# A change to a kernel

A Trainium2 kernel in Tile for eight cores. Each change is traced through the code before it is run; then its result is given, and at the end why.

## The inputs

From the reference program:

~~~python
D_MODEL = 2048
BATCH = 1
SEQ = 256
DEPTH = 1
PLE_DIM = 256
HGRN_HEADS = 8
HGRN_HEAD_DIM = 128
HGRN_WIDTH = HGRN_HEADS * HGRN_HEAD_DIM
HGRN_CHUNK = 64
MOBA_HEADS = 8
MOBA_HEAD_DIM = 128
MOBA_WIDTH = MOBA_HEADS * MOBA_HEAD_DIM
MOBA_BLOCK = 256
MOBA_TOPK = 3
MOBA_QBLOCK = 64
ROPE_THETA = 10000.0
N_GROUPS = 4
EXPERTS_PER_GROUP = 8
N_EXPERTS = N_GROUPS * EXPERTS_PER_GROUP
TOPK_IN_GROUP = 2
D_EXPERT = 512
MOE_ROW_BLOCK = 128
IN_COLS = 4 * HGRN_WIDTH + 3 * MOBA_WIDTH + 2 * D_MODEL
EPS = 1e-6
NEG_INF = -1e30
kernel_name = "hybrid_hgrn2_moba_hmoe_block"
_drawn_inputs = setup_float32
def setup_float32(seed: int = 0) -> dict:
    key = jax.random.key(0)
    ks = jax.random.split(key, 20)
    f32 = jnp.float32
    nrm = lambda k, shape, s: jax.random.normal(k, shape, f32) * s
    gain = lambda k, shape: 1.0 + 0.02 * jax.random.normal(k, shape, f32)
    return {
        "x": nrm(ks[0], (BATCH, SEQ, D_MODEL), 1.0),
        "p": nrm(ks[1], (DEPTH, BATCH, SEQ, PLE_DIM), 1.0),
        "norm_mix_g": gain(ks[2], (DEPTH, D_MODEL)),
        "w_in": nrm(ks[3], (DEPTH, D_MODEL, IN_COLS), D_MODEL ** -0.5),
        "hgrn_lb_raw": nrm(ks[4], (DEPTH + 1, HGRN_WIDTH), 0.5),
        "hgrn_norm_g": gain(ks[5], (DEPTH, HGRN_HEAD_DIM)),
        "w_up_hgrn": nrm(ks[6], (DEPTH, HGRN_WIDTH, D_MODEL), HGRN_WIDTH ** -0.5),
        "w_up_moba": nrm(ks[7], (DEPTH, MOBA_WIDTH, D_MODEL), MOBA_WIDTH ** -0.5),
        "w_out": nrm(ks[8], (DEPTH, D_MODEL, D_MODEL), D_MODEL ** -0.5),
        "norm_ffn_g": gain(ks[9], (DEPTH, D_MODEL)),
        "w_router_group": nrm(ks[10], (DEPTH, D_MODEL, N_GROUPS), D_MODEL ** -0.5),
        "w_router_expert": nrm(ks[11], (DEPTH, D_MODEL, N_EXPERTS), D_MODEL ** -0.5),
        "w_exp_gate": nrm(ks[12], (DEPTH, N_EXPERTS, D_MODEL, D_EXPERT), D_MODEL ** -0.5),
        "w_exp_up": nrm(ks[13], (DEPTH, N_EXPERTS, D_MODEL, D_EXPERT), D_MODEL ** -0.5),
        "w_exp_down": nrm(ks[14], (DEPTH, N_EXPERTS, D_EXPERT, D_MODEL), D_EXPERT ** -0.5),
        "norm_ple_g": gain(ks[15], (DEPTH, D_MODEL)),
        "w_ple_gate": nrm(ks[16], (DEPTH, D_MODEL, D_MODEL), D_MODEL ** -0.5),
        "w_ple_proj": nrm(ks[17], (DEPTH, PLE_DIM, D_MODEL), PLE_DIM ** -0.5),
        "norm_final_g": gain(ks[18], (D_MODEL,)),
    }
def setup_float32(seed=0):
    import zlib
    import numpy as np
    out = dict(_drawn_inputs(seed))
    spreads = {}
    factors = {'hgrn_norm_g': 3.319, 'norm_ple_g': 49.601, 'norm_final_g': 8.09, 'norm_ffn_g': 2.817}
    for name, (base, spread) in spreads.items():
        noise = np.random.default_rng([zlib.crc32(name.encode()), seed]).standard_normal(out[name].shape)
        drawn = base * np.exp(spread * noise) if base else spread * noise
        out[name] = __import__('jax').numpy.asarray(drawn.astype(out[name].dtype))
    for name, factor in factors.items():
        out[name] = (out[name] * factor).astype(out[name].dtype)
    return out
def setup_inputs():
    return {k: jnp.asarray(v).astype(jnp.bfloat16) for k, v in setup_float32(0).items()}
~~~

## The kernel

This version passes the check below. Parts that the changes do not touch are left out, as marked.

~~~python
import numpy as np
from contextlib import ExitStack
import concourse.bass as bass
import concourse.tile as tile
from concourse import mybir
from concourse.libnrt import PhysicalAddress, get_dma_mask_from_physical, logical_to_physical_core_id
BF = mybir.dt.bfloat16
H16 = mybir.dt.float16
F32 = mybir.dt.float32
U8 = mybir.dt.uint8
I8 = mybir.dt.int8
I32 = mybir.dt.int32
A = mybir.ActivationFunctionType
O = mybir.AluOpType
AX = mybir.AxisListType
ET = mybir.EngineType
ALL8 = ("core_a", "core_b", "hbm")
GROUPS = [list(range(8))]
EPS = 1e-6
RK = 2.5247633
RS = RK * RK / 256.0
D = 2048
STEP = 32
NLE = "natural_log_exp_and_others"
EXPSET = "exp_and_others"
# ... lines 26 to 42 left out
def _trig():
    inv = (10000.0 ** (-np.arange(64, dtype=np.float32) / np.float32(64))).astype(np.float32)
    ang = np.arange(256, dtype=np.float32)[None, :] * inv[:, None]
    return np.concatenate([np.cos(ang), np.sin(ang)], 1).astype(np.float16)
def kernel(tc, ins, outs):
    nc = tc.nc
    trig_d = nc.inline_tensor(_trig(), name="cst_trig")
    pid = nc.partition_id()
    V, S, G, T, SP = nc.vector, nc.scalar, nc.gpsimd, nc.tensor, nc.sync
    w_in = ins["w_in"][0]
    with ExitStack() as ctx:
# ... lines 54 to 57 left out
        def ps(shape, dt=F32):
            return pp.tile(shape, dt, name="ps", tag="ps")
        def sb(name, shape, dt=F32, tag=None, bufs=None):
            if tag is None:
                return mp.tile(shape, dt, name=name)
            return mp.tile(shape, dt, name=name, tag=tag, bufs=bufs or 1)
        def tmp(name, shape=(128, 256), dt=F32):
            return mp.tile(list(shape), dt, name=name, tag="t1", bufs=8)
        def big(name, tag, dt, pat, **kw):
            n = 4160 if dt in (BF, H16) else 2080
            t = mp.tile([128, n], dt, name=name, tag=tag)
            return t[:, 0:n - n // 65].rearrange(pat, **kw)
        dmas = []
        def wload(srcs, shape, sub=None, into=None, grain=512):
            t = wp.tile([128] + shape, BF, name="w", tag="w") if into is None else into
            dsts = [t[:]] if sub is None else sub(t)
            for d_, s_ in zip(dsts, srcs):
                n_ = d_.shape[1]
                m_ = max(1, n_ * d_.shape[2] // grain)
                for h_ in range(m_):
# ... lines 78 to 80 left out
                    if len(dmas) >= ahead:
                        tc.add_manual_dep(
                            i_.ins, dmas[-ahead].ins.name,
                            mybir.DependencyInfo(mybir.DependencyClass.Sync, mybir.DependencyReason.DATA),
                            reason="pace the weight stream",
                        )
                    dmas.append(i_)
            return t
        def allgather(stream, send, recv, pat="R p f -> S p R f", behind=None):
            with tc.collective(replica_groups=GROUPS, shared_outs=[recv], sems=1, stream=stream) as cc:
                (r,) = cc.sems
                inc = cc.remote_dma_broadcast_einops(recv, send, remote_sem=r, repeat=pat)
                if behind is not None:
                    tc.add_manual_dep(cc.last_trigger.ins, behind.ins.name,
                                      mybir.DependencyInfo(mybir.DependencyClass.NoSync, mybir.DependencyReason.SCHED_ONLY),
                                      reason="the smaller exchange first")
                cc.wait_inc(r, inc, acquire=[recv])
            return cc.last_trigger
        def alltoall(stream, send, recv):
            with tc.collective(replica_groups=GROUPS, shared_outs=[recv], sems=1, stream=stream) as cc:
                (r_,) = cc.sems
                inc = cc.remote_dma_broadcast_einops(recv, send, remote_sem=r_, rearrange="R p S f -> S p R f")
                cc.wait_inc(r_, inc, acquire=[recv])
        def to_rank0(stream, sends, recv, sums, sums_recv):
            with tc.collective(replica_groups=GROUPS, shared_outs=[recv[:, 0], recv[:, 1], *sums_recv], sems=6, stream=stream) as cc:
                def share(a):
                    inc = cc.remote_dma_broadcast_einops(sums_recv[a], sums[a], remote_sem=cc.sems[2 + a], local_sem=cc.sems[4 + a],
                                                         repeat="R p f -> S p R f")
                    cc.wait_inc(cc.sems[2 + a], inc, acquire=[sums_recv[a]])
                share(0)
                for arm in tc.SwitchCoreId([ET.Pool], n=256):
                    rank = arm.logical % 8
                    to = logical_to_physical_core_id(arm.logical - rank, arm.node_id_4, trn_type="TRN2")
                    pa, mask = PhysicalAddress.from_phys(to), get_dma_mask_from_physical(arm.pa.phys, to)
                    for a in range(2):
                        cc.remote_dma(recv[:, a, rank, :], sends[a], remote_sem=cc.sems[a], pid=pa.pnc, routing_id=pa.rid,
                                      dma_engine_mask=mask)
                        if rank == 0:
                            n = 0
                            for k in range(8):
                                src = logical_to_physical_core_id(arm.logical + k, arm.node_id_4, trn_type="TRN2")
                                n += bin(get_dma_mask_from_physical(src, to)).count("1")
                            cc.wait_inc(cc.sems[a], n, acquire=[recv[:, a]])
                share(1)
                for a in range(2):
                    cc.wait_inc(cc.sems[4 + a], nc.gpsimd.remote_dma_broadcast_local_sem_inc, acquire_for_writing=[sums[a]],
                                block_collective=True)
        def swap(stream, send, recv):
            with tc.collective(replica_groups=GROUPS, shared_outs=[recv], sems=1, stream=stream) as cc:
                (r,) = cc.sems
                for arm in tc.SwitchCoreId([ET.Pool], n=256):
                    rank = arm.logical % 8
                    to = logical_to_physical_core_id(arm.logical - rank + (rank ^ 1), arm.node_id_4, trn_type="TRN2")
                    pa, mask = PhysicalAddress.from_phys(to), get_dma_mask_from_physical(arm.pa.phys, to)
                    cc.remote_dma(recv, send, remote_sem=r, pid=pa.pnc, routing_id=pa.rid, dma_engine_mask=mask)
                    back = get_dma_mask_from_physical(to, arm.pa.phys)
                    cc.wait_inc(r, bin(back).count("1"), acquire=[recv])
        def kp(ap):
            return ap.rearrange("(k p) c -> p k c", p=128)
        ctx.enter_context(tc.manual_schedule(engines={ET.PE, ET.Activation, ET.DVE, ET.SP}))
        x_sb = big("x_sb", "B0", BF, "p (a d) -> p a d", a=2)
        xs = ins["x"][0].rearrange("(a p) d -> p a d", p=128)
        for a in range(2):
            SP.dma_start(out=x_sb[:, a, :], in_=xs[:, a, :])
        rows = sb("rows", [19, 128], BF)
        S.dma_start(out=rows[0:16, :], in_=ins["norm_mix_g"][0].rearrange("(k p) -> k p", p=128))
        SP.dma_start(out=rows[16:17, :], in_=ins["hgrn_norm_g"][:, :])
        SP.dma_start(out=rows[17:19, :], in_=ins["hgrn_lb_raw"][:, :])
# ... lines 149 to 151 left out
        V.tensor_scalar(out=identb_[:], in0=diff[:], scalar1=0.0, scalar2=None, op0=O.is_equal)
        V.tensor_scalar(out=trib_[:], in0=diff[:], scalar1=0.0, scalar2=None, op0=O.is_gt)
# ... lines 154 to 158 left out
        V.tensor_copy(out=iota_[:], in_=tcol[:, 0:32])
        iotab = iota_[:]
        slot_i32 = sb("slot_i32", [128, 1], I32)
        V.tensor_scalar(out=slot_i32[:], in0=srow[:, 0:1], scalar1=31, scalar2=None, op0=O.bitwise_and)
        slot_i = sb("slot_i", [128, 1])
        V.tensor_copy(out=slot_i[:], in_=slot_i32[:])
        xbits = sb("xbits", [128, 128], I32, tag="t1", bufs=8)
        V.tensor_tensor(out=xbits[:], in0=srow[:], in1=tcol[:], op=O.bitwise_xor)
        xf = sb("xf", [128, 128], tag="t1", bufs=8)
        V.tensor_mul(out=xf[:], in0=xbits[:], in1=trib)
        V.tensor_scalar(out=xbits[:], in0=xf[:].bitcast(I32), scalar1=23, scalar2=None, op0=O.logical_shift_right)
        cstm = sb("cstm", [128, 8, 128], U8)
        V.tensor_copy(out=cstm[:, 0, :], in_=identb)
# ... lines 172 to 174 left out
        V.tensor_scalar(out=neg[:], in0=diff[:], scalar1=-64.0, scalar2=None, op0=O.is_equal)
        V.scalar_tensor_tensor(out=rotb, in0=diff[:], scalar=64.0, in1=neg[:], op0=O.is_equal, op1=O.subtract)
        own_, oth_, pair_ = pid % 2, (pid + 1) % 2, (pid // 2) * 256
        def pair_cols(base):
            return [wload([kp(w_in[kk * 1024:(kk + 1) * 1024, bass.ds(pair_ + base, 256)])], [8, 256], grain=1024) for kk in range(2)]
# ... lines 180 to 186 left out
        for nm, base in (("a", 7168), ("b", 9216)):
            for kk in range(2):
                w_g[nm, kk] = wload([kp(w_in[kk * 1024:(kk + 1) * 1024, bass.ds(pid * 256 + base, 256)])], [8, 256], grain=1024)
        w_uh = wload([kp(ins["w_up_hgrn"][0])], [8, 256])
        w_um = wload([kp(ins["w_up_moba"][0])], [8, 256])
# ... lines 192 to 201 left out
        G.tensor_copy(out=identf[:], in_=identb)
        identh = sb("identh", [128, 128], H16)
        G.tensor_copy(out=identh[:], in_=identb)
        ehot_ = sb("ehot", [128, 4], BF)
        G.affine_select(out=ehot_[:], in_=onesb[:, 0:4], pattern=[[-32, 4]], compare_op=O.is_ge, fill=0.0, base=0, channel_multiplier=1)
        G.affine_select(out=ehot_[:], in_=ehot_[:], pattern=[[32, 4]], compare_op=O.is_ge, fill=0.0, base=31, channel_multiplier=-1)
        ehot = ehot_[:]
        twice = sb("twice", [64, 2, 64], H16)
        G.tensor_copy(out=twice[:], in_=identb[0:64, 0:64].unsqueeze(1).to_broadcast([64, 2, 64]))
        causal = sb("causal", [128, 128])
        G.tensor_scalar(out=causal[:], in0=trib, scalar1=-1e30, scalar2=None, op0=O.mult)
# ... lines 213 to 217 left out
        S.activation(out=jk[0][:], in_=x_sb[:, 0, :], func=A.Square, accum_out=ss0[:, 0:1])
# ... lines 219 to 221 left out
        V.tensor_copy(out=par[:], in_=pr[:])
        g_mix, g_hn, lbr = par[:, 0:16], par[:, 16:17], par[:, 17:19]
        V.scalar_tensor_tensor(out=jk[1][:], in0=x_sb[:, 1, :], scalar=1.0, in1=x_sb[:, 1, :], op0=O.mult, op1=O.mult,
                               accum_out=ss0[:, 1:2])
# ... lines 226 to 238 left out
        V.tensor_sub(out=th[:], in0=lbr[:, 0:1], in1=lbr[:, 1:2])
        V.tensor_scalar(out=th[:], in0=th[:], scalar1=-80.0, scalar2=None, op0=O.max)
# ... lines 241 to 256 left out
        S.dma_start(out=rows2[0:2, :], in_=ins["norm_ple_g"][0].rearrange("(k p) -> k p", p=128))
        S.dma_start(out=rows2[2:4, :], in_=ins["norm_ffn_g"][0].rearrange("(k p) -> k p", p=128))
        gffn_b = sb("gffn_b", [128, 256], BF)
        grow = sb("grow", [1, 512], BF)
        S.dma_start(out=grow[:, 0:256], in_=ins["norm_ffn_g"][:, :])
        S.dma_start(out=grow[:, 256:512], in_=ins["norm_final_g"][:].rearrange("(a d) -> a d", a=1))
        S.dma_start(out=wr_b[:, :, 0:4], in_=kp(ins["w_router_group"][0]))
        S.dma_start(out=wr_b[:, :, 4:36], in_=kp(ins["w_router_expert"][0]))
        xo = sb("xo", [128, 2, 256], BF)
        G.tensor_copy(out=xo[:], in_=x_sb[:, :, bass.ds(pid * 256, 256)])
        S.preload_act_table_set(EXPSET)
        lb = sb("lb", [128, 1])
        V.tensor_scalar(out=lb[:], in0=th[:], scalar1=1.0, scalar2=None, op0=O.add)
        V.reciprocal(out=lb[:], in_=lb[:])
        hA = sb("hA", [128, 1])
        V.tensor_scalar(out=hA[:], in0=lb[:], scalar1=-0.5, scalar2=0.5, op0=O.mult, op1=O.add)
        hB = sb("hB", [128, 1])
        V.tensor_scalar(out=hB[:], in0=lb[:], scalar1=0.5, scalar2=0.5, op0=O.mult, op1=O.add)
        gn = sb("gn", [128, 1])
        V.tensor_scalar(out=gn[:], in0=g_hn, scalar1=0.5, scalar2=None, op0=O.mult)
        def projT(w, two, mid=None):
            p_ = ps([128, 256])
            for kt in range(16):
                T.matmul(p_[:], lhsT=w(kt), rhs=xh[:, kt, :], start=kt == 0, stop=kt == 15 and not two)
                if two:
                    T.matmul(p_[:], lhsT=w(kt), rhs=xl[:, kt, :], start=False, stop=kt == 15)
                if mid is not None:
                    mid(kt)
            return p_
        def pair_proj(w, two, blocks=(0, 1), p_=None, mid=None):
            p_ = ps([128, 512]) if p_ is None else p_
            for kt in range(16):
                for b in blocks:
                    w_ = w[kt // 8][:, kt % 8, b * 128:(b + 1) * 128]
                    o_, first, last = p_[:, b * 256:(b + 1) * 256], kt == 0 and b == blocks[0], kt == 15 and b == blocks[-1]
                    T.matmul(o_, lhsT=w_, rhs=xh[:, kt, :], start=first, stop=last and not two)
                    if two:
                        T.matmul(o_, lhsT=w_, rhs=xl[:, kt, :], start=False, stop=last)
                if kt == 7 and mid is not None:
                    mid()
            return p_
        prb = ps([128, 256])
        p_fq = pair_proj(w_fq, False, mid=lambda: T.matmul(prb[:], lhsT=onesf[:, 0:128], rhs=dg[:].rearrange("p a t -> p (a t)"),
                                                           start=True, stop=True))
        rsB = sb("rsB", [128, 256])
        V.tensor_copy(out=rsB[:], in_=prb[:])
        cosR = sb("cosR", [128, 256], tag="cosR")
        sinR = sb("sinR", [128, 256])
        def flat(t):
            return t[:].rearrange("p k t -> p (k t)")
        def mine(t):
            return flat(t)[:, bass.ds(own_ * 256, 256)]
        def theirs(t):
            return flat(t)[:, bass.ds(oth_ * 256, 256)]
        def share(stream, p_, both, recv):
            z = tmp("z_" + stream)
            V.tensor_mul(out=z[:], in0=p_[:, bass.ds(oth_ * 256, 256)], in1=rsB[:])
            swap(stream, z[:], recv[:])
            V.tensor_mul(out=mine(both), in0=p_[:, bass.ds(own_ * 256, 256)], in1=rsB[:])
# ... lines 316 to 318 left out
        def gate_z(p_, name):
            z = tmp(name)
            V.tensor_mul(out=z[:], in0=p_[:], in1=rsB[:])
            return z
        def tanh_half(z, name, out=None):
            t_ = tmp(name) if out is None else out
            S.activation(out=t_[:] if out is None else out, in_=z, func=A.Tanh, scale=0.5)
            return t_
        t_fq = sb("t_fq", [128, 2, 256], tag="x1")
        S.activation(out=mine(t_fq), in_=mine(z_fq), func=A.Tanh, scale=0.5)
        S.activation(out=theirs(t_fq), in_=r_fq[:], func=A.Tanh, scale=0.5)
        V.tensor_copy(out=theirs(z_fq), in_=r_fq[:])
        zq = z_fq[:, 1, :]
        fg = tmp("fg")
        V.tensor_scalar(out=fg[:], in0=t_fq[:, 0, :], scalar1=hA[:, 0:1], scalar2=hB[:, 0:1], op0=O.mult, op1=O.add)
        V.tensor_scalar(out=fg[:], in0=fg[:], scalar1=1e-19, scalar2=None, op0=O.max)
        kk_ = sb("kk", [128, 256], tag="kk")
        V.tensor_scalar(out=kk_[:], in0=fg[:], scalar1=-1.0, scalar2=1.0, op0=O.mult, op1=O.add)
        kk16 = sb("kk16", [128, 256], H16)
        G.tensor_copy(out=kk16[:], in_=kk_[:])
        q2 = sb("q2", [128, 256], tag="q2")
        V.scalar_tensor_tensor(out=q2[:], in0=t_fq[:, 1, :], scalar=1.0, in1=zq, op0=O.add, op1=O.mult)
        q16 = sb("q16", [128, 256], H16)
        G.tensor_copy(out=q16[:], in_=q2[:])
        S.preload_act_table_set(NLE)
        lf = tmp("lf")
        S.activation(out=lf[:], in_=fg[:], func=A.Ln)
        bb = sb("bb", [128, 256], tag="bb")
        V.tensor_tensor_scan(out=bb[:], data0=onesf[:], data1=lf[:], initial=0.0, op0=O.mult, op1=O.add)
# ... lines 348 to 369 left out
        def level(l):
            p_s = ps([128, 2, 128])
            for i in range(2):
                sl = slice(i * 128, (i + 1) * 128)
                if l < 0:
                    T.matmul(p_s[:, i, :], lhsT=kk16[:, sl], rhs=q16[:, sl], start=True, stop=True)
                else:
                    T.matmul(p_s[:, i, :], lhsT=kd[:, l, sl], rhs=qd[:, l, sl], start=True, stop=True)
            V.copy_predicated(out=acc[:], mask=cstm[:, l + 1:l + 2, :].to_broadcast([128, 2, 128]), data=p_s[:])
        def gate_proj(nm, j, two, mid=None):
            return projT(lambda kt: w_g[nm, kt // 8][:, kt % 8, j * 128:(j + 1) * 128], two, mid)
        V.tensor_mul(out=cosR[:], in0=p_tr[:, 0:256], in1=rsB[:])
        V.tensor_mul(out=sinR[:], in0=p_tr[:, 256:512], in1=rsB[:])
# ... lines 383 to 391 left out
        V.tensor_copy(out=par2[:], in_=pr2[:])
        g_ple, g_ffn = par2[:, 0:2], par2[:, 2:4]
        V.tensor_scalar(out=g_ple, in0=g_ple, scalar1=1.0 / 32.0, scalar2=None, op0=O.mult)
# ... lines 395 to 398 left out
        V.tensor_copy(out=wrs[:, :, 0:36], in_=wr[:])
        V.tensor_sub(out=wrs[:, :, 36:72], in0=wr[:], in1=wrs[:, :, 0:36])
# ... lines 401 to 403 left out
        def fold_T(g):
            pt = ps([128, 2, 2, 128], BF)
            for i in range(2):
                for j in range(2):
                    T.transpose(pt[:, i, j, :], w_o[g // 4][:, 2 * (g % 4) + i, j * 128:(j + 1) * 128], identb)
            wTs[g] = mp.tile([128, 2, 2, 128], BF, name="wT", tag="t1", bufs=8)
            S.activation(out=wTs[g][:], in_=pt[:], func=A.Copy)
        def fold(g):
            if g % 4 == 0:
                wTs["p"] = ps([128, 4, 2, 36])
            pw = wTs["p"]
            for i in range(2):
                for j in range(2):
                    for h in range(2):
                        T.matmul(pw[:, g % 4, i, :], lhsT=wTs[g][:, i, j, :], rhs=wrs[:, j, h * 36:(h + 1) * 36],
                                 start=g % 4 == 0 and i + j + h == 0, stop=g % 4 == 3 and i + j + h == 3)
            if g % 4 == 3:
                S.activation(out=sndW[:, g - 3:g + 1], in_=pw[:], func=A.Copy)
        def x_logits():
            pt = ps([128, 2, 256], BF)
            for j in range(2):
                for a in range(2):
                    T.transpose(pt[:, j, a * 128:(a + 1) * 128], xo[:, a, j * 128:(j + 1) * 128], identb)
            xoT = mp.tile([128, 2, 256], BF, name="xoT", tag="t1", bufs=8)
            S.activation(out=xoT[:], in_=pt[:], func=A.Copy, scale=2.0)
            pl = ps([36, 256])
            for j in range(2):
                for h in range(2):
                    T.matmul(pl[:], lhsT=wrs[:, j, h * 36:(h + 1) * 36], rhs=xoT[:, j, :], start=j + h == 0, stop=j + h == 2)
            S.activation(out=lgx[:], in_=pl[:], func=A.Copy)
# ... lines 434 to 454 left out
        def rope(who, out):
            ra, rb = tmp("ra"), tmp("rb")
            V.tensor_mul(out=ra[:], in0=p_kq[:, bass.ds(who * 256, 256)], in1=cosR[:])
            V.tensor_mul(out=rb[:], in0=p_r[:, bass.ds(who * 256, 256)], in1=sinR[:])
            V.tensor_add(out=out, in0=ra[:], in1=rb[:])
# ... lines 460 to 466 left out
        V.tensor_copy(out=theirs(z_vg), in_=r_vg[:])
        V.tensor_mul(out=gt["b"][:, 0, :], in0=p_gb0[:], in1=rsB[:])
        p_vh = ps([128, 2, 128])
        vh = sb("vhh", [128, 2, 128], tag="kk")
        def between(kt):
            if kt % 2 == 0 and kt < 12:
                fold_T(2 + kt // 2)
                fold(kt // 2)
            if kt == 5:
                for a in range(2):
                    T.transpose(p_vh[:, a, :], z_vg[:, 0, a * 128:(a + 1) * 128], identf[:])
                S.activation(out=vh[:], in_=p_vh[:], func=A.Copy)
# ... lines 479 to 484 left out
        V.tensor_scalar(out=og3[:], in0=zog, scalar1=-80.0, scalar2=None, op0=O.max)
        S.activation(out=og3[:], in_=og3[:], func=A.Exp, scale=-1.0)
        S.activation(out=og3[:], in_=og3[:], func=A.Ln, bias=onesf[:, 0:1])
        S.activation(out=og3[:], in_=og3[:], func=A.Exp, scale=-1.0)
# ... lines 489 to 493 left out
        V.scalar_tensor_tensor(out=og3[:], in0=og3[:], scalar=gn[:, 0:1], in1=zog, op0=O.mult, op1=O.mult)
        sc01 = sb("sc01", [128, 128])
        S.activation(out=sc01[:], in_=p_s7[:], func=A.Copy)
        rope(own_, mine(kq))
        V.tensor_copy(out=theirs(kq), in_=r_kq[:])
# ... lines 499 to 503 left out
        S.activation(out=osq[:], in_=p_o[:], func=A.Square)
        V.tensor_mul(out=gt["b"][:, 1, :], in0=p_gb1[:], in1=rsB[:])
# ... lines 506 to 508 left out
        S.activation(out=rso[:], in_=p_m[:], func=A.Ln, scale=0.25 / 128.0, bias=epsb[:, 0:1])
        S.activation(out=rso[:], in_=rso[:], func=A.Exp, scale=-0.5)
        S.preload_act_table_set(EXPSET)
        V.tensor_mul(out=rso[:], in0=rso[:], in1=og3[:])
        oh = tmp("oh")
        V.tensor_mul(out=oh[:], in0=p_o[:], in1=rso[:])
        sndH = sb("sndH8", [128, 1024], U8, tag="sndH")[:, 0:772]
        evH = mp.tile([128, 8320], U8, name="evH", tag="B3")[:, 0:8192].rearrange("p (r f) -> p r f", r=8)[:, :, 0:772]
        def parts(t):
            return t[..., 0:512].bitcast(H16), t[..., 512:768].bitcast(I8), t[..., 768:772].bitcast(F32)
        s_hi, s_lo, s_sc = parts(sndH)
        top = sb("top", [128, 1])
        V.tensor_copy(out=s_hi, in_=oh[:])
        V.tensor_reduce(out=top[:], in_=oh[:], axis=AX.X, op=O.max, apply_absolute_value=True)
        V.tensor_scalar(out=s_sc, in0=top[:], scalar1=1e-30, scalar2=2.0 ** -11 / 127.0, op0=O.max, op1=O.mult)
        V.reciprocal(out=top[:], in_=s_sc)
        rest = tmp("rest")
        V.tensor_sub(out=rest[:], in0=oh[:], in1=s_hi)
        V.tensor_scalar(out=s_lo, in0=rest[:], scalar1=top[:, 0:1], scalar2=None, op0=O.mult)
# ... lines 528 to 532 left out
        P_ = [sb("P0", [128, 128], H16), sb("P1", [128, 256], H16)]
# ... lines 534 to 561 left out
        PT = sb("PT", [128, 3, 128], H16)
# ... lines 563 to 577 left out
        def up_h(j):
            p_ = ps([128, 256])
            for i in range(2):
                for r in range(8):
                    T.matmul(p_[:], lhsT=w_uh[:, r, j * 128:(j + 1) * 128], rhs=low[:, r, :] if i else parts(evH[:, r, :])[0],
                             start=r == 0 and i == 0, stop=r == 7 and i == 1)
            return p_
        def gated(nm, j, p_):
            m_ = tmp("m" + nm)
            V.scalar_tensor_tensor(out=m_[:], in0=gt[nm][:, j, :], scalar=1.0, in1=p_[:], op0=O.add, op1=O.mult)
            return m_
        def up_m(j):
            p_ = ps([128, 256])
            for r in range(8):
                T.matmul(p_[:], lhsT=w_um[:, r, j * 128:(j + 1) * 128], rhs=evA[:, r, :], start=r == 0, stop=r == 7)
            return p_
# ... lines 594 to 596 left out
        def merge(j, ma, p_):
            m_ = gated("b", j, p_)
            V.tensor_add(out=sndM[j], in0=m_[:], in1=ma[:])
            evM.append(b0[:, 0] if j == 0 else big("evM1", "B1", H16, "p (r f) -> p r f", r=8)[:, :, 0:256])
            allgather("e2%d" % j, sndM[j], evM[j])
            V.tensor_add(out=m_[:], in0=m_[:], in1=ma[:])
            return m_
        def logits(j, m_):
            T.matmul(p_l[:], lhsT=wW[:, j * 36:(j + 1) * 36], rhs=m_[:], start=j == 0, stop=j == 1)
        ma0 = gated("a", 0, up_h(0))
        m0_ = merge(0, ma0, up_m(0))
        p_uh1 = up_h(1)
        p_ga1 = gate_proj("a", 1, True)
        wW = sb("wW", [128, 72])
        V.tensor_reduce(out=wW[:], in_=evW[:].rearrange("p r f -> p f r"), axis=AX.X, op=O.add)
        logits(0, m0_)
        tanh_half(gate_z(p_ga1, "gz")[:], "", out=gt["a"][:, 1, :])
# ... lines 614 to 620 left out
        p_gr = ps([128, 512])
        T.matmul(p_gr[:], lhsT=onesb[0:1, :], rhs=grow[:], start=True, stop=True)
        V.tensor_scalar(out=gfin_b[:], in0=p_gr[:, 256:512], scalar1=1.0 / 16.0, scalar2=None, op0=O.mult)
        V.tensor_copy(out=gffn_b[:], in_=p_gr[:, 0:256])
        p_x = [ps([128, 256]) for a in range(2)]
        def x1_mm(j, a):
            for r in range(8):
                kt = 2 * r + j
                T.matmul(p_x[a][:], lhsT=evM[j][:, r, a * 128:(a + 1) * 128], rhs=w_o[kt // 8][:, kt % 8, :],
                         start=j == 0 and r == 0, stop=j == 1 and r == 7)
# ... lines 631 to 636 left out
        for j in range(2):
            for a in range(2):
                x1_mm(j, a)
        V.tensor_reduce(out=lgo[:], in_=evR[:].rearrange("p r t -> p t r"), axis=AX.X, op=O.add)
        allgather("e3b", lgo[:], evL[:])
        for a in range(2):
            V.scalar_tensor_tensor(out=x1[:, a, :], in0=p_x[a][:], scalar=0.5, in1=xo[:, a, :], op0=O.mult, op1=O.add)
            S.activation(out=jk2[:], in_=x1[:, a, :], func=A.Square, accum_out=ss1[:, a:a + 1])
        V.tensor_mul(out=x1g[:].rearrange("p (a c) -> p a c", a=2), in0=x1[:], in1=gffn_b[:].unsqueeze(1).to_broadcast([128, 2, 256]))
# ... lines 646 to 651 left out
        gmx = sb("gmx", [128, 2, 1])
        V.reduce_max(out=gmx[:], in_=lg[:, :, 0:4], axis=AX.X)
        goh = sb("goh", [128, 2, 4])
        V.tensor_tensor(out=goh[:], in0=lg[:, :, 0:4], in1=gmx[:].to_broadcast([128, 2, 4]), op=O.is_equal)
        V.tensor_scalar(out=goh[:], in0=goh[:], scalar1=1e30, scalar2=-1e30, op0=O.mult, op1=O.add)
        em = sb("em", [128, 2, 32])
        for a in range(2):
            V.tensor_tensor(out=em[:, a, :].rearrange("p (g e) -> p g e", g=4),
                            in0=lg[:, a, 4:36].rearrange("p (g e) -> p g e", g=4),
                            in1=goh[:, a, :].unsqueeze(2).to_broadcast([128, 4, 8]), op=O.add)
        m8 = sb("m8", [128, 2, 8])
        for a in range(2):
# ... lines 664 to 666 left out
        p_c = ps([128, 2, 32])
        T.matmul(p_c[:, 0, :], lhsT=trib, rhs=selb[:, 0, :], start=True, stop=True)
        T.matmul(p_c[:, 1, :], lhsT=onesb[:], rhs=selb[:, 0, :], start=True, stop=False)
        T.matmul(p_c[:, 1, :], lhsT=trib, rhs=selb[:, 1, :], start=False, stop=True)
        sel = sb("sel", [128, 2, 32])
        V.tensor_scalar(out=sel[:], in0=selb[:], scalar1=-512.0, scalar2=512.0, op0=O.mult, op1=O.add)
        pos = sb("pos", [128, 2, 32], BF)
        V.tensor_add(out=pos[:], in0=sel[:], in1=p_c[:])
# ... lines 675 to 677 left out
        def choose(chosen, pos_):
            for h in range(2):
                for a in range(2):
                    es = slice(16 * h, 16 * h + 16)
                    V.tensor_tensor(out=chosen[:, a, :].rearrange("p (e s) -> p e s", e=32)[:, es, :],
                                    in0=iotab.unsqueeze(1).to_broadcast([128, 16, 32]),
                                    in1=pos_[:, a, es].unsqueeze(2).to_broadcast([128, 16, 32]), op=O.is_equal)
        choose(selm, pos)
        def gather(stream, chosen, send, recv):
            for h in range(2):
                for j in range(2):
                    p_g = ps([128, 512])
                    for a in range(2):
                        T.matmul(p_g[:], lhsT=x1g[:, a * 256 + j * 128:a * 256 + (j + 1) * 128],
                                 rhs=chosen[:, a, h * 512:(h + 1) * 512], start=a == 0, stop=a == 1)
                    dst, src = send[:, 4 * h:4 * h + 4, j, :], p_g[:].rearrange("p (s q) -> p s q", s=4)
                    if j == 0:
                        V.tensor_copy(out=dst, in_=src)
                    else:
                        S.activation(out=dst, in_=src, func=A.Copy)
            alltoall(stream, send.rearrange("p s j q -> p s (j q)"), recv.rearrange("p r j q -> p r (j q)"))
        xg = sb("xg", [128, 8, 2, 128], BF, tag="B4")
        gather("e3a", selm, xgs, xg[:])
# ... lines 701 to 703 left out
        most = sb("most", [128, 1])
        V.reduce_max(out=most[:], in_=p_n[:], axis=AX.X)
        most_i = sb("most_i", [128, 1], I32)
        V.tensor_copy(out=most_i[:], in_=most[:])
        S.preload_act_table_set(NLE)
        u1 = sb("u1", [128, 2, 1])
        V.tensor_reduce(out=u1[:], in_=evS1[:].rearrange("p r f -> p f r"), axis=AX.X, op=O.add)
        rs2 = sb("rs2", [128, 2, 1])
        S.activation(out=rs2[:], in_=u1[:], func=A.Ln, scale=1.0 / D, bias=epsb[:, 0:1])
# ... lines 713 to 717 left out
        ge = sb("ge", [128, 2, 4])
        for a in range(2):
            S.activation(out=ge[:, a, :], in_=gd[:, a, :], func=A.Exp, accum_out=gsum[:, a, :])
        own = sb("own", [128, 2, 5])
        V.tensor_copy(out=own[:, :, 0:4], in_=em[:, :, bass.ds(pid * 4, 4)])
        V.tensor_copy(out=own[:, :, 4:5], in_=m8[:, :, 1:2])
        V.tensor_sub(out=own[:], in0=own[:], in1=m8[:, :, 0:1].to_broadcast([128, 2, 5]))
        V.tensor_mul(out=own[:], in0=own[:], in1=rs2[:].to_broadcast([128, 2, 5]))
        eo = sb("eo", [128, 2, 5])
        S.activation(out=eo[:], in_=own[:], func=A.Exp)
        S.preload_act_table_set(EXPSET)
        den = sb("den", [128, 2, 1])
        V.scalar_tensor_tensor(out=den[:], in0=eo[:, :, 4:5], scalar=1.0, in1=gsum[:], op0=O.add, op1=O.mult)
        V.reciprocal(out=den[:], in_=den[:])
        inf5 = sb("inf5", [128, 2, 5])
        V.tensor_mul(out=inf5[:, :, 0:4], in0=eo[:, :, 0:4], in1=den[:].to_broadcast([128, 2, 4]))
        V.tensor_copy(out=inf5[:, :, 4:5], in_=rs2[:])
        selmf = sb("selmf", [128, 2, 128], tag="cosR")
        G.tensor_copy(out=selmf[:], in_=selm[:, :, bass.ds(pid * 128, 128)])
        ev6 = mp.tile([128, 2, 8, 256], BF, name="ev6", tag="B3")
        G.memset(ev6[:], 1.0)
        spare = {25: sb("wxB5", [128, 4, 512], BF, tag="B5")}
        for i, tag in enumerate(("B2", "B1", "B0")):
            two = big("wx" + tag, tag, BF, "p (h k f) -> p h k f", h=2, k=4)
            for h in range(2):
                spare[26 + 2 * i + h] = two[:, h]
        p_gate = ps([128, 512])
        p_up = ps([128, 512])
        wg_d, wu_d, wd_d = ins["w_exp_gate"][0], ins["w_exp_up"][0], ins["w_exp_down"][0]
        for kq_ in range(4):
            ch = {}
            for e in range(4):
                for nm, w_ in (("g", wg_d), ("u", wu_d)):
                    n_ = kq_ * 8 + 2 * e + (nm == "u")
                    ch[nm, e] = wload([w_[e, kq_ * 512:(kq_ + 1) * 512, :].rearrange("(k p) f -> p k f", p=128)], [4, 512],
                                      into=spare.get(n_))
            for k in range(4):
                kt = kq_ * 4 + k
                for nm, p_ in (("g", p_gate), ("u", p_up)):
                    for e in range(4):
                        T.matmul(p_[32 * e:32 * e + 32, :], lhsT=xg[:, kt // 2, kt % 2, 32 * e:32 * e + 32], rhs=ch[nm, e][:, k, :],
                                 start=kt == 0, stop=kt == 15, tile_position=(0, 32 * e))
            if kq_ == 0:
# ... lines 761 to 768 left out
        def slot_scales(p_):
# ... lines 770 to 774 left out
            ws = sb("ws", [128, 1], tag="ws")
            V.reduce_sum(out=ws[:], in_=wtmp[:], axis=AX.X)
            hrs = sb("hrs", [128, 1], tag="hrs")
            V.tensor_scalar(out=hrs[:], in0=rs_s, scalar1=0.5, scalar2=None, op0=O.mult)
# ... lines 779 to 781 left out
        def glu(p_gate, p_up, scales, tg, actT):
            hrs, wsr = scales
            S.activation(out=tg, in_=p_gate[:], func=A.Tanh, scale=hrs[:, 0:1])
            V.scalar_tensor_tensor(out=tg, in0=tg, scalar=1.0, in1=p_gate[:], op0=O.add, op1=O.mult)
            act = sb("act", [128, 512], BF, tag="kk")
            V.scalar_tensor_tensor(out=act[:], in0=p_up[:], scalar=wsr[:, 0:1], in1=tg, op0=O.mult, op1=O.mult)
            p_at = ps([128, 4, 128], BF)
            for k in range(4):
                T.transpose(p_at[:, k, :], act[:, k * 128:(k + 1) * 128], identb)
            V.tensor_copy(out=actT[:], in_=p_at[:])
# ... lines 792 to 798 left out
        def slots_T(pos_, dst):
            p_pt2 = ps([32, 256], BF)
            for a in range(2):
                T.transpose(p_pt2[:, a * 128:(a + 1) * 128], pos_[:, a, :], identb)
            posT = sb("posT", [32, 256], BF, tag="posT")
            V.tensor_copy(out=posT[:], in_=p_pt2[:])
            for r in range(8):
                p_r = ps([128, 256])
                T.matmul(p_r[:], lhsT=expand[:, 4 * r:4 * r + 4, :].rearrange("k e s -> k (e s)"), rhs=posT[:], start=True, stop=True)
                V.tensor_scalar(out=dst[:, r, :], in0=p_r[:], scalar1=slot_i[:, 0:1], scalar2=None, op0=O.is_equal)
        slots_T(pos, selT)
        most_r = nc.values_load(most_i[0:1, 0:1], engines=[ET.PE, ET.Activation, ET.DVE, ET.Pool], min_val=0, max_val=256)
        def further(rd):
            with tc.If(most_r > STEP * rd):
                pos_ = sb("pos_", [128, 2, 32], BF, tag="pos_")
                V.tensor_scalar(out=pos_[:], in0=pos[:], scalar1=-float(STEP) * rd, scalar2=None, op0=O.add)
                g2 = big("g2", "B1", BF, "p (h q) -> p h q", h=2)
                chosen = g2[:, 0, :].rearrange("p (a s) -> p a s", a=2)
                send = g2[:, 1, :].rearrange("p (s j q) -> p s j q", s=8, j=2)
                recv = sb("recv", [128, 8, 2, 128], BF, tag="B4")
                choose(chosen, pos_)
                gather("o3", chosen, send, recv[:])
                chosen_f = sb("chosen_f", [128, 2, 128], tag="cosR")
                G.tensor_copy(out=chosen_f[:], in_=chosen[:, :, bass.ds(pid * 128, 128)])
                p_ = ps([128, 5])
                for a in range(2):
                    T.matmul(p_[:], lhsT=chosen_f[:, a, :], rhs=inf5[:, a, :], start=a == 0, stop=a == 1)
                scales = slot_scales(p_)
                def load(src):
                    w = mp.tile([128, 512], BF, name="w1", tag="t1", bufs=8)
                    G.dma_start(out=w[:], in_=src)
                    return w
                pg, pu = ps([128, 512]), ps([128, 512])
                for kt in range(16):
                    for d_, p_ in ((wg_d, pg), (wu_d, pu)):
                        for e in range(4):
                            w = load(d_[e, kt * 128:(kt + 1) * 128, :])
                            T.matmul(p_[32 * e:32 * e + 32, :], lhsT=recv[:, kt // 2, kt % 2, 32 * e:32 * e + 32], rhs=w[:],
                                     start=kt == 0, stop=kt == 15, tile_position=(0, 32 * e))
                aT = sb("aT", [128, 4, 128], BF, tag="sndM0")
# ... lines 839 to 864 left out
        for n in range(4):
# ... lines 866 to 868 left out
            for e in range(4):
# ... lines 870 to 872 left out
                else:
                    wd[e] = wp.tile([128, 4, 512], BF, name="w", tag="w")
            if n == 3:
                for e, k in order:
                    wload([wd_d[e, k * 128:(k + 1) * 128, n * 512:(n + 1) * 512].unsqueeze(1)], None,
                          into=wd[e], sub=lambda t: [t[:, k:k + 1, :]])
            for e, k in order:
                for i in range(2):
# ... lines 881 to 888 left out
        w_pg = [wp.tile([128, 8, 256], BF, name="w", tag="w") for _ in range(2)]
        def load_pg(lo, hi, behind):
            i_ = SP.dma_start(out=w_pg[lo // 8][:, lo % 8:lo % 8 + hi - lo, :], in_=kp(ins["w_ple_gate"][0, lo * 128:hi * 128, :]))
            tc.add_manual_dep(i_.ins, behind.ins.name,
                              mybir.DependencyInfo(mybir.DependencyClass.Sync, mybir.DependencyReason.DATA),
                              reason="behind the exchange")
            dmas.append(i_)
# ... lines 896 to 899 left out
        for j in range(2):
            alltoall("e4%d" % j, sndY[:, j], evY[:, j])
        def rsqrt_fast(name, u):
            yi, w, s_ = sb(name + "y", [128, 1], I32), sb(name + "w", [128, 1]), sb(name + "s", [128, 1])
            y = yi[:].bitcast(F32)
            def guess():
                V.tensor_scalar(out=yi[:], in0=u[:].bitcast(I32), scalar1=-0.5, scalar2=1597319615.0, op0=O.mult, op1=O.add)
            def square():
                V.scalar_tensor_tensor(out=w[:], in0=y, scalar=u[:, 0:1], in1=y, op0=O.mult, op1=O.mult)
            def inner():
                V.scalar_tensor_tensor(out=s_[:], in0=w[:], scalar=3.26384856, in1=w[:], op0=O.subtract, op1=O.mult)
            def outer():
                V.scalar_tensor_tensor(out=y, in0=s_[:], scalar=4.78856524, in1=y, op0=O.add, op1=O.mult)
            return y, [guess, square, inner, outer]
        def keep_busy(n):
            p_w = ps([128, 256])
            for _ in range(n):
                T.matmul(p_w[:], lhsT=identb, rhs=selT[:, 0, :], start=True, stop=True)
        keep_busy(4)
        p_pt = ps([128, 2, 256], BF)
# ... lines 920 to 938 left out
        def combine(a, between=None):
            ta = slice(a * 128, (a + 1) * 128)
            for j in range(2):
# ... lines 942 to 946 left out
                made = V.scalar_tensor_tensor(out=sndP[:, a, j, :], in0=p_[:], scalar=g_ple[:, j:j + 1], in1=x1Tg[:, j, ta],
                                              op0=O.mult, op1=O.add)
                if a == 1 and j == 0:
                    load_pg(15, 16, made)
# ... lines 951 to 953 left out
        def send_pieces():
            for a, j in pieces:
                allgather("e5%d%d" % (a, j), sndP[:, a, j, :], evP[:, a, j], behind=sums_sent[0] if a == 1 else None)
            pieces.clear()
        pieces, sums_sent = [], []
        def tokens_first(a, js=(0, 1)):
            for j in js:
                if j == 0:
                    p_x2.append(ps([128, 2, 128]))
                T.transpose(p_x2[a][:, j, :], x2T[:, a, j, :], identf[:])
        def sums(a):
            p_ss = ps([128, 1])
            for j in range(2):
                T.matmul(p_ss[:], lhsT=sq[:, a, j, :], rhs=onesb[:, 0:1], start=j == 0, stop=j == 1)
            V.tensor_scalar(out=ss2[a][:], in0=p_ss[:], scalar1=RS / D, scalar2=RS * EPS / 8.0, op0=O.mult, op1=O.add)
            sums_sent.append(allgather("e5s%d" % a, ss2[a][:], evS[a][:].unsqueeze(2)))
        combine(0)
        send_pieces()
        combine(1, lambda: sums(0))
        send_pieces()
        p_zz = [ps([128, 256]) for _ in range(2)]
        def gate_z2(a, jrs):
            for j, r in jrs:
                kt = 2 * r + j
                T.matmul(p_zz[a][:], lhsT=evP[:, a, j, r, :], rhs=w_pg[kt // 8][:, kt % 8, :],
                         start=j == 0 and r == 0, stop=j == 1 and r == 7)
        def residual(a, lo=0, hi=256):
            V.tensor_add(out=hx[:, a, lo:hi], in0=p_x2[a][:].rearrange("p j c -> p (j c)")[:, lo:hi], in1=hpp[:, a, lo:hi])
        u2 = [sb("u2%d" % a, [128, 1]) for a in range(2)]
        hr, steps = zip(*[rsqrt_fast("hr%d" % a, u2[a]) for a in range(2)])
        x3 = sb("x3", [128, 2, 256], H16, tag="kr")
        snd6 = [sb("snd6%d" % a, [128, 256], BF) for a in range(2)]
        sndF = [sb("sndF%d" % a, [128, 2]) for a in range(2)]
        evF = [sb("evF%d" % a, [128, 8, 2]) for a in range(2)]
        for a in range(2):
            G.memset(sndF[a][:], RS * EPS / 8.0)
        l16 = sb("l16", [128, 1])
        G.memset(l16[:], float(np.log(RK)))
        tz = [tmp("tz", dt=H16) for _ in range(2)]
        def rms(a):
            V.tensor_reduce(out=u2[a][:], in_=evS[a][:], axis=AX.X, op=O.add)
        def finish(a, other=iter(())):
            def some(n):
                for _, step in zip(range(n), other):
                    step()
            S.activation(out=tz[a][:], in_=p_zz[a][:], func=A.Tanh, scale=hr[a])
            some(1)
            V.tensor_mul(out=tz[a][:], in0=tz[a][:], in1=hpp[:, a, :])
            some(1)
            V.tensor_add(out=x3[:, a, :], in0=tz[a][:], in1=hx[:, a, :])
            some(1)
            S.activation(out=jk2[:], in_=x3[:, a, :], func=A.Square, scale=(RS / D) ** 0.5, accum_out=sndF[a][:, 0:1])
            V.tensor_mul(out=snd6[a][:], in0=x3[:, a, :], in1=gfin_b[:])
            some(1)
        tokens_first(0)
        tokens_first(1, (0,))
        residual(0)
        gate_z2(0, [(0, r) for r in range(7)])
        rms(0)
        steps[0][0]()
        sums(1)
        for step in steps[0][1:]:
            step()
        residual(1, 0, 128)
        gate_z2(0, [(1, r) for r in range(7)] + [(0, 7), (1, 7)])
        rms(1)
        finish(0, iter(steps[1]))
        gate_z2(1, [(j, r) for j in range(2) for r in range(8)])
        tokens_first(1, (1,))
        residual(1, 128, 256)
        finish(1)
        S.preload_act_table_set(NLE)
        to_rank0("e6", [s[:] for s in snd6], ev6, [s[:] for s in sndF], [s[:] for s in evF])
        od = outs[0][0].rearrange("(a p) d -> p a d", p=128)
        ot = [sb("ot%d" % a, [128, D], BF, tag="B%d" % (4 + a)) for a in range(2)]
        d3 = [ev6[:, a] for a in range(2)]
        o3 = [ot[a][:].rearrange("p (r c) -> p r c", r=8) for a in range(2)]
        def scaled(a, lo, hi, rf, n):
            if n < 256:
                S.activation(out=o3[a][:, lo:hi, n:256], in_=d3[a][:, lo:hi, n:256], func=A.Copy, scale=rf)
            V.tensor_scalar(out=o3[a][:, lo:hi, 0:n], in0=d3[a][:, lo:hi, 0:n], scalar1=rf, scalar2=None, op0=O.mult)
            SP.dma_start(out=od[:, a, lo * 256:hi * 256], in_=ot[a][:, lo * 256:hi * 256])
        uf0 = sb("uf0", [128, 1])
        V.tensor_reduce(out=uf0[:], in_=evF[0][:], axis=AX.XY, op=O.add)
        rf0, steps = rsqrt_fast("rf", uf0)
        for step in steps:
            step()
        scaled(0, 0, 2, rf0, 256)
        scaled(0, 2, 5, rf0, 192)
        scaled(0, 5, 8, rf0, 256)
        uj = sb("uj", [128, 8, 2])
        uf1 = sb("uf1", [128, 1])
        rf1 = sb("rf1", [128, 1])
        S.activation(out=uj[:], in_=evF[1][:], func=A.Copy, accum_out=uf1[:])
        S.activation(out=rf1[:], in_=uf1[:], func=A.Ln)
        S.activation(out=rf1[:], in_=rf1[:], func=A.Exp, scale=-0.5, bias=l16[:, 0:1])
        scaled(1, 0, 2, rf1[:, 0:1], 192)
        scaled(1, 2, 5, rf1[:, 0:1], 160)
        scaled(1, 5, 8, rf1[:, 0:1], 160)
~~~

## The check

Each version is built for the chip and then run in the instruction-level simulator with its race detector on. The run must end, and the outputs must be finite and agree with the reference within bounds. A version can fail by a data race, a semaphore race, a deadlock, NaN or inf, wrong values, a read of memory that it has not written, or a refusal by the build. The simulator fills memory that was never written with NaN and refuses most reads of bytes that still belong to an earlier tile. Tile gives a tile its slot at its first write; tiles of one tag take their slots in the order in which the code first writes them, while other ready work may be reordered; a deadlock over slots is found when the kernel is built.

## Change 1, to the kernel above

~~~diff
--- before.py
+++ after.py
@@ -101,30 +101,20 @@
                 (r_,) = cc.sems
                 inc = cc.remote_dma_broadcast_einops(recv, send, remote_sem=r_, rearrange="R p S f -> S p R f")
                 cc.wait_inc(r_, inc, acquire=[recv])
-        def to_rank0(stream, sends, recv, sums, sums_recv):
-            with tc.collective(replica_groups=GROUPS, shared_outs=[recv[:, 0], recv[:, 1], *sums_recv], sems=6, stream=stream) as cc:
-                def share(a):
-                    inc = cc.remote_dma_broadcast_einops(sums_recv[a], sums[a], remote_sem=cc.sems[2 + a], local_sem=cc.sems[4 + a],
-                                                         repeat="R p f -> S p R f")
-                    cc.wait_inc(cc.sems[2 + a], inc, acquire=[sums_recv[a]])
-                share(0)
+        def to_rank0(stream, pairs):
+            with tc.collective(replica_groups=GROUPS, shared_outs=[recv for _, recv in pairs], sems=len(pairs), stream=stream) as cc:
                 for arm in tc.SwitchCoreId([ET.Pool], n=256):
                     rank = arm.logical % 8
                     to = logical_to_physical_core_id(arm.logical - rank, arm.node_id_4, trn_type="TRN2")
                     pa, mask = PhysicalAddress.from_phys(to), get_dma_mask_from_physical(arm.pa.phys, to)
-                    for a in range(2):
-                        cc.remote_dma(recv[:, a, rank, :], sends[a], remote_sem=cc.sems[a], pid=pa.pnc, routing_id=pa.rid,
-                                      dma_engine_mask=mask)
+                    for (send, recv), sem in zip(pairs, cc.sems):
+                        cc.remote_dma(recv[:, rank, :], send, remote_sem=sem, pid=pa.pnc, routing_id=pa.rid, dma_engine_mask=mask)
                         if rank == 0:
                             n = 0
                             for k in range(8):
                                 src = logical_to_physical_core_id(arm.logical + k, arm.node_id_4, trn_type="TRN2")
                                 n += bin(get_dma_mask_from_physical(src, to)).count("1")
-                            cc.wait_inc(cc.sems[a], n, acquire=[recv[:, a]])
-                share(1)
-                for a in range(2):
-                    cc.wait_inc(cc.sems[4 + a], nc.gpsimd.remote_dma_broadcast_local_sem_inc, acquire_for_writing=[sums[a]],
-                                block_collective=True)
+                            cc.wait_inc(sem, n, acquire=[recv])
         def swap(stream, send, recv):
             with tc.collective(replica_groups=GROUPS, shared_outs=[recv], sems=1, stream=stream) as cc:
                 (r,) = cc.sems
@@ -736,6 +726,9 @@
         G.tensor_copy(out=selmf[:], in_=selm[:, :, bass.ds(pid * 128, 128)])
         ev6 = mp.tile([128, 2, 8, 256], BF, name="ev6", tag="B3")
         G.memset(ev6[:], 1.0)
+        evF = [sb("evF%d" % a, [128, 8, 2]) for a in range(2)]
+        for a in range(2):
+            G.memset(evF[a][:], 1.0)
         spare = {25: sb("wxB5", [128, 4, 512], BF, tag="B5")}
         for i, tag in enumerate(("B2", "B1", "B0")):
             two = big("wx" + tag, tag, BF, "p (h k f) -> p h k f", h=2, k=4)
@@ -984,7 +977,6 @@
         x3 = sb("x3", [128, 2, 256], H16, tag="kr")
         snd6 = [sb("snd6%d" % a, [128, 256], BF) for a in range(2)]
         sndF = [sb("sndF%d" % a, [128, 2]) for a in range(2)]
-        evF = [sb("evF%d" % a, [128, 8, 2]) for a in range(2)]
         for a in range(2):
             G.memset(sndF[a][:], RS * EPS / 8.0)
         l16 = sb("l16", [128, 1])
@@ -1004,7 +996,7 @@
             some(1)
             S.activation(out=jk2[:], in_=x3[:, a, :], func=A.Square, scale=(RS / D) ** 0.5, accum_out=sndF[a][:, 0:1])
             V.tensor_mul(out=snd6[a][:], in0=x3[:, a, :], in1=gfin_b[:])
-            some(1)
+            some(2)
         tokens_first(0)
         tokens_first(1, (0,))
         residual(0)
@@ -1018,12 +1010,15 @@
         gate_z2(0, [(1, r) for r in range(7)] + [(0, 7), (1, 7)])
         rms(1)
         finish(0, iter(steps[1]))
+        to_rank0("e60", [(sndF[0][:], evF[0][:]), (snd6[0][:], ev6[:, 0])])
+        uf0 = sb("uf0", [128, 1])
+        rf0, steps = rsqrt_fast("rf", uf0)
         gate_z2(1, [(j, r) for j in range(2) for r in range(8)])
         tokens_first(1, (1,))
         residual(1, 128, 256)
-        finish(1)
+        finish(1, iter([lambda: V.tensor_reduce(out=uf0[:], in_=evF[0][:], axis=AX.XY, op=O.add)] + steps))
+        to_rank0("e61", [(sndF[1][:], evF[1][:]), (snd6[1][:], ev6[:, 1])])
         S.preload_act_table_set(NLE)
-        to_rank0("e6", [s[:] for s in snd6], ev6, [s[:] for s in sndF], [s[:] for s in evF])
         od = outs[0][0].rearrange("(a p) d -> p a d", p=128)
         ot = [sb("ot%d" % a, [128, D], BF, tag="B%d" % (4 + a)) for a in range(2)]
         d3 = [ev6[:, a] for a in range(2)]
@@ -1033,11 +1028,6 @@
                 S.activation(out=o3[a][:, lo:hi, n:256], in_=d3[a][:, lo:hi, n:256], func=A.Copy, scale=rf)
             V.tensor_scalar(out=o3[a][:, lo:hi, 0:n], in0=d3[a][:, lo:hi, 0:n], scalar1=rf, scalar2=None, op0=O.mult)
             SP.dma_start(out=od[:, a, lo * 256:hi * 256], in_=ot[a][:, lo * 256:hi * 256])
-        uf0 = sb("uf0", [128, 1])
-        V.tensor_reduce(out=uf0[:], in_=evF[0][:], axis=AX.XY, op=O.add)
-        rf0, steps = rsqrt_fast("rf", uf0)
-        for step in steps:
-            step()
         scaled(0, 0, 2, rf0, 256)
         scaled(0, 2, 5, rf0, 192)
         scaled(0, 5, 8, rf0, 256)
~~~

### Trace

1. The diff, hunk by hunk.
   - `to_rank0` becomes `to_rank0(stream, pairs)`. It loses both `share` broadcasts, four semaphores and the two `block_collective=True` waits. `sems=len(pairs)` gives 2 per call.
   - `evF[0]`, `evF[1]` ([128, 8, 2] F32) move up beside `ev6`, and each gets `G.memset(..., 1.0)`.
   - The old creation of `evF` after `sndF` goes.
   - In `finish`, the last `some(1)` becomes `some(2)`.
   - `to_rank0("e60", ...)` is called after `finish(0)`, and `uf0`, `rf0`, `steps` are made there. `finish(1)` gets five steps. `to_rank0("e61", ...)` follows it, before the NLE preload.
   - The old reduce of `evF[0]` and its step loop are removed before `scaled(0, ...)`.

2. Shapes and indices. Pair 0 of e60 is `(sndF[0][:], evF[0][:])`: `recv[:, rank, :]` is [128, 2] F32 and the send is [128, 2] F32. Pair 1 is `(snd6[0][:], ev6[:, 0])`: `ev6` is [128, 2, 8, 256], so `ev6[:, 0]` is [128, 8, 256] and `recv[:, rank, :]` is [128, 256] BF, equal to `snd6[0]`. Rank 0 fills row 0, rank 3 row 3, rank 7 row 7. For e61 the destinations are `evF[1]` and `ev6[:, 1]`. The two calls write disjoint bytes. The comprehension's `recv` has its own scope, and the loop's `recv` is bound before use.

3. Semaphore counts. Each sender issues one DMA per pair with `remote_sem=sem` and a mask of engines from itself to rank 0. Rank 0 sums `bin(get_dma_mask_from_physical(src, to)).count("1")` for k = 0 to 7, its own copy included, and waits for that sum on the same `sem`. Could the small [128, 2] transfer give fewer increments than the [128, 256] one? Both are sent with the same `mask`, and rank 0 counts the bits of each sender's mask. The Trainium skill's DMA page requires the full count before data counts as landed. The wait asks for the full count on each of two separate semaphores, so one transfer's increments cannot meet the other's wait. Closed by `zip(pairs, cc.sems)`.

4. Who writes `evF` where? Before, the broadcast filled it on every core. Now only rank 0 receives. Cores 1 to 7 still run `V.tensor_reduce(out=uf0[:], in_=evF[0][:], ...)` and `S.activation(out=uj[:], in_=evF[1][:], ...)`. Is that a read of unwritten bytes? `G.memset(evF[a][:], 1.0)` covers all 16 floats of every partition, on every core. There the sum is 16; the integer guess and its one refinement are finite, and Ln(16) = 2.77 is finite. Their `ev6` is 1.0 as well, so their outputs stay finite as before.

5. Does rank 0's memset race with an arriving remote write? The memset is issued with the expert phase. The remote writes go out only after `finish(0)` on each core, and that needs `evS[0]` and `evP` data that rank 0 sends through e5, itself after the e4 exchanges. `evF` is also listed in `shared_outs`, the mechanism under which the `ev6` memset already sits. A late Pool memset would have to come after rank 0's own e60 block, which Tile's write tracking on the same tile forbids. The local order is set by the two writes to one tile, and the remote one by `shared_outs`.

6. Step counting. `zip(range(n), other)` tests the range first, so a finished range takes nothing from `other`. `finish(0, iter(steps[1]))`: 1 + 1 + 1 takes guess, square, inner; `some(2)` takes outer and then runs dry. `hr[1]` is therefore complete before `finish(1)` reads it as a scale. `finish(1)` has reduce, guess, square, inner, outer: 1 + 1 + 1 + 2 = 5. So `rf0` is complete before `scaled(0, 0, 2, rf0, 256)`. Is the rebinding `rf0, steps = rsqrt_fast("rf", uf0)` harmful to `steps[1]`? `iter(steps[1])` was consumed inside `finish(0)` earlier, and `steps[0]` before that.

7. Operands of e60. `sndF[0]` has column 1 from `G.memset(sndF[a][:], RS * EPS / 8.0)` and column 0 from the Square's `accum_out`; `snd6[0]` comes from the vector multiply. All are in `finish(0)` or earlier. Rank 0's sum is over 8 × 2 values: eight partial squares plus 8 × RS·EPS/8, the same total as under the broadcast. Values agree.

8. Deadlock around the early e60. On rank 0 the Pool block waits for all eight `sndF[0]`, then all eight `snd6[0]`. The peers' data for these needs `finish(0)`, thus e5s0, e5s1 (`rms(1)` precedes `finish(0)` in the vector order) and the token-half-0 pieces. Could rank 0's Pool still owe any of these? e50x, e51x and e5s1 are written before e60. Rank 0's own e60 has its data only after `rms(1)` has received e5s1. The half-1 pieces come from `combine(1)`, before `finish(0)` on the same vector queue, and their triggers precede e60 in the code, so `gate_z2(1)` gets its data.

9. The vector engine now stalls in `finish(1)` at the reduce until `evF[0]` arrives. Does e60 need anything behind that stall, on any core? Peers' e60 sends read only half-0 data finished earlier. e61 needs `snd6[1]` behind the stall, but e60 does not wait for e61. The arrows all run forward: `finish(0)`, e60, reduce, rest of `finish(1)`, e61. No cycle.

10. The removed waits. The old local-semaphore waits protected `sums[a]` for writing. After e60 nothing writes `sndF[0]` or `snd6[0]`, and after e61 nothing writes the other two, so no reuse depended on them. The old `snd6` sends carried no local semaphore either. How the builder ends a collective without one is not printed; `swap`, with the same `remote_dma` form and no `local_sem`, is the printed parallel, and here the sources are additionally never rewritten.

11. The reads on rank 0. `acquire=[recv]` covers all of `evF[a]` and `ev6[:, a]`. `scaled(0, ...)` reads `ev6[:, 0]` while e61 writes `ev6[:, 1]`: offsets 0 to 4095 and 4096 to 8191 bytes of the row, disjoint. `uf0` and the `rf` tiles are single-writer on the vector engine.

12. Operand legality and tables. The memsets are GpSimd on SBUF, with no PSUM. `finish(1)`'s Tanh and Square are issued before `S.preload_act_table_set(NLE)`, and the Ln and Exp after. Tags are unchanged and `evF` takes the same 128 bytes per partition in total, only earlier. Semaphores fall from 6 in one collective to 2 in each of two.

13. Weighing. No fault was established. The riskiest new access is the `evF[0]` reduce in `finish(1)`: its bytes come from remote DMAs on rank 0 and from a memset elsewhere. It is closed by `cc.wait_inc(sem, n, acquire=[recv])` on rank 0 and by the memset on the rest. What remains is builder behaviour with two back-to-back rank-dependent collectives, where cores 1 to 7 call no `cc.wait_inc`. The forecast is that the version passes.

Verdict before the run: it passes the check (chance of passing: 77 in 100).

### Result

The version passed the check.

## Why change 1 passed

A near version read memory that it had not written, or went out of bounds:

~~~text
concourse.bass_interp.WorkerFailure: Worker process crashed during simulation: 4 (exit code 1), 6 (exit code 1), 7 (exit code 1), 8 (exit code 1)
Worker 4 raised RuntimeError: Attempt to read data for sbuf tensor evF0_8919 (id: 1708) accessed memory that's uninitialized
(The other workers' errors are in this exception's `raised`, and on stderr.)
~~~

From that version to this one:

~~~diff
--- before.py
+++ after.py
@@ -727,4 +727,7 @@
         ev6 = mp.tile([128, 2, 8, 256], BF, name="ev6", tag="B3")
         G.memset(ev6[:], 1.0)
+        evF = [sb("evF%d" % a, [128, 8, 2]) for a in range(2)]
+        for a in range(2):
+            G.memset(evF[a][:], 1.0)
         spare = {25: sb("wxB5", [128, 4, 512], BF, tag="B5")}
         for i, tag in enumerate(("B2", "B1", "B0")):
@@ -975,5 +978,4 @@
         snd6 = [sb("snd6%d" % a, [128, 256], BF) for a in range(2)]
         sndF = [sb("sndF%d" % a, [128, 2]) for a in range(2)]
-        evF = [sb("evF%d" % a, [128, 8, 2]) for a in range(2)]
         for a in range(2):
             G.memset(sndF[a][:], RS * EPS / 8.0)
@@ -995,5 +997,5 @@
             S.activation(out=jk2[:], in_=x3[:, a, :], func=A.Square, scale=(RS / D) ** 0.5, accum_out=sndF[a][:, 0:1])
             V.tensor_mul(out=snd6[a][:], in0=x3[:, a, :], in1=gfin_b[:])
-            some(1)
+            some(2)
         tokens_first(0)
         tokens_first(1, (0,))
@@ -1009,10 +1011,13 @@
         rms(1)
         finish(0, iter(steps[1]))
+        to_rank0("e60", [(sndF[0][:], evF[0][:]), (snd6[0][:], ev6[:, 0])])
+        uf0 = sb("uf0", [128, 1])
+        rf0, steps = rsqrt_fast("rf", uf0)
         gate_z2(1, [(j, r) for j in range(2) for r in range(8)])
         tokens_first(1, (1,))
         residual(1, 128, 256)
-        finish(1)
+        finish(1, iter([lambda: V.tensor_reduce(out=uf0[:], in_=evF[0][:], axis=AX.XY, op=O.add)] + steps))
+        to_rank0("e61", [(sndF[1][:], evF[1][:]), (snd6[1][:], ev6[:, 1])])
         S.preload_act_table_set(NLE)
-        to_rank0("e6", [p for a in range(2) for p in ((sndF[a][:], evF[a][:]), (snd6[a][:], ev6[:, a]))])
         od = outs[0][0].rearrange("(a p) d -> p a d", p=128)
         ot = [sb("ot%d" % a, [128, D], BF, tag="B%d" % (4 + a)) for a in range(2)]
@@ -1024,9 +1029,4 @@
             V.tensor_scalar(out=o3[a][:, lo:hi, 0:n], in0=d3[a][:, lo:hi, 0:n], scalar1=rf, scalar2=None, op0=O.mult)
             SP.dma_start(out=od[:, a, lo * 256:hi * 256], in_=ot[a][:, lo * 256:hi * 256])
-        uf0 = sb("uf0", [128, 1])
-        V.tensor_reduce(out=uf0[:], in_=evF[0][:], axis=AX.XY, op=O.add)
-        rf0, steps = rsqrt_fast("rf", uf0)
-        for step in steps:
-            step()
         scaled(0, 0, 2, rf0, 256)
         scaled(0, 2, 5, rf0, 192)
~~~

The change could most easily have broken in `evF`. The removed `share` broadcasts filled it on all eight cores, while the new `cc.remote_dma(recv[:, rank, :], ...)` goes to rank 0 only. All cores still run `V.tensor_reduce(out=uf0[:], in_=evF[0][:], ...)` and `S.activation(out=uj[:], in_=evF[1][:], ...)`. `G.memset(evF[a][:], 1.0)` gives ranks 1 to 7 defined bytes.

The near version already sends pairs to rank 0 but creates `evF` beside `sndF` with no memset. Its message says that a read of `evF0` met uninitialized memory; the only printed reader of `evF[0]` is the `uf0` reduce. The deciding rule, that most reads of a tile need an earlier write of that tile on that core, comes from the message and the stated check. The mapping from workers to ranks is not printed.

With the memset, ranks 1 to 7 sum 16 ones, so their scales are finite. On rank 0 the readers wait for the real data through `acquire=[recv]`. The join pads the announced count on the other arms, so their reads are not held for data that never comes. The early memset also lies before the exchanges on which every peer's e60 data depends, and `evF` stands in `shared_outs`.

The trace in hindsight. The forecast was right. Step 4 decided it: it named the lost broadcast, the reads on cores 1 to 7 and the memset, and the near run confirms that hazard.

Step 8 is false in "the Pool block waits for all eight `sndF[0]`, then all eight `snd6[0]`": the one `cc.wait_inc` line left in `to_rank0` has no `block_collective=True`, so it only declares the count and Pool is not held; later accesses to `evF[0]` and `ev6[:, 0]` wait. Its finding of no deadlock survives.

Step 10's doubt about ending without a local semaphore and step 13's doubt about two rank-dependent collectives are settled for the simulator by the pass. Neither was tried on a chip.

To carry over. When an all-core broadcast becomes a send to one rank, check that every other core which still reads the receive buffer has a local write to all of it, placed before the remote writes can arrive.
